# A change to a kernel

A Trainium2 kernel in raw Bass. Each change is traced through the code before it is run; then its result is given, and at the end why.

## The inputs

From the reference program:

~~~python
D_MODEL = 1024
BATCH = 1
SEQ = 256
DEPTH = 1
DEC_BATCH = 8
DEC_SEQ = 4
PAST_LEN = 1024
PAGE_SIZE = 128
MIX_W = D_MODEL
POOL_W = MIX_W // 2
POOL_WINDOWS = (2, 4, 8, 16)
N_POOL_GROUPS = 4
POOL_GW = POOL_W // N_POOL_GROUPS
POOL_STATE = 15
ATT_W = MIX_W - POOL_W
HEAD_DIM = 128
N_HEADS = ATT_W // HEAD_DIM
IDX_HEADS = 8
IDX_DIM = 64
TOPK_MAX = 256
ROPE_THETA = 10000.0
Q_BLOCK = 128
N_KEYS = 128
N_EXPERTS = N_KEYS * N_KEYS
PEER_HEADS = 8
PEER_TOPK = 16
PEER_QDIM = 256
PEER_HALF = PEER_QDIM // 2
PEER_BLOCK = 128
EPS = 1e-6
SPLIT_SIZES = (POOL_W, N_HEADS * HEAD_DIM, HEAD_DIM, HEAD_DIM, IDX_HEADS * IDX_DIM, IDX_DIM, IDX_HEADS)
IN_W = POOL_W + N_HEADS * HEAD_DIM + 2 * HEAD_DIM + IDX_HEADS * IDX_DIM + IDX_DIM + IDX_HEADS
kernel_name = "hybrid_pool_dsa_peer_step"
_drawn_inputs = setup_inputs
def setup_inputs(seed: int = 0) -> dict:
    key = jax.random.key(seed)
    ks = jax.random.split(key, 24)
    f32 = jnp.float32
    n_pages = PAST_LEN // PAGE_SIZE
    n_used = DEC_BATCH * n_pages
    n_pool = (n_used * 5 + 3) // 4
    nrm = lambda k, shape, s: jax.random.normal(k, shape, f32) * s
    perm = jax.random.permutation(ks[0], n_pool)[:n_used]
    return {
        "x_prompt": nrm(ks[1], (BATCH, SEQ, D_MODEL), 1.0),
        "x_sample": nrm(ks[2], (DEC_BATCH, DEC_SEQ, D_MODEL), 1.0),
        "cache_k": nrm(ks[3], (DEPTH, n_pool, PAGE_SIZE, HEAD_DIM), 1.0),
        "cache_v": nrm(ks[4], (DEPTH, n_pool, PAGE_SIZE, HEAD_DIM), 1.0),
        "cache_ik": nrm(ks[5], (DEPTH, n_pool, PAGE_SIZE, IDX_DIM), 1.0),
        "state_pool": nrm(ks[6], (DEPTH, DEC_BATCH, POOL_STATE, POOL_W), 1.0),
        "page_table": perm.reshape(DEC_BATCH, n_pages).astype(jnp.int32),
        "norm1_g": 1.0 + nrm(ks[7], (DEPTH, D_MODEL), 0.02),
        "w_in": nrm(ks[8], (DEPTH, D_MODEL, IN_W), D_MODEL ** -0.5),
        "q_norm_g": 1.0 + nrm(ks[9], (DEPTH, HEAD_DIM), 0.02),
        "k_norm_g": 1.0 + nrm(ks[10], (DEPTH, HEAD_DIM), 0.02),
        "w_pool": nrm(ks[11], (DEPTH, N_POOL_GROUPS, POOL_GW, POOL_GW), POOL_GW ** -0.5),
        "pool_scale": 1.0 + nrm(ks[12], (DEPTH, POOL_W), 0.1),
        "w_o": nrm(ks[13], (DEPTH, MIX_W, D_MODEL), MIX_W ** -0.5),
        "norm2_g": 1.0 + nrm(ks[14], (DEPTH, D_MODEL), 0.02),
        "w_pq": nrm(ks[15], (DEPTH, D_MODEL, PEER_HEADS * PEER_QDIM), D_MODEL ** -0.5),
        "sub_keys": nrm(ks[16], (DEPTH, PEER_HEADS, 2, N_KEYS, PEER_HALF), PEER_HALF ** -0.5),
        "expert_u": nrm(ks[17], (DEPTH, N_EXPERTS, D_MODEL), D_MODEL ** -0.5),
        "expert_v": nrm(ks[18], (DEPTH, N_EXPERTS, D_MODEL), 0.35),
    }
def setup_inputs(seed=0):
    import zlib
    import numpy as np
    out = dict(_drawn_inputs(seed))
    spreads = {}
    factors = {'q_norm_g': 5.968, 'norm2_g': 2.8}
    for name, (base, spread) in spreads.items():
        noise = np.random.default_rng([zlib.crc32(name.encode()), seed]).standard_normal(out[name].shape)
        drawn = base * np.exp(spread * noise) if base else spread * noise
        out[name] = __import__('jax').numpy.asarray(drawn.astype(out[name].dtype))
    for name, factor in factors.items():
        out[name] = (out[name] * factor).astype(out[name].dtype)
    return out
~~~

## The kernel

This version passes the check below. Parts that the changes do not touch are left out, as marked.

~~~python
from contextlib import ExitStack
import numpy as np
import concourse.bass as bass
from concourse import mybir
ALU = mybir.AluOpType
ACT = mybir.ActivationFunctionType
AX = mybir.AxisListType.X
F32 = mybir.dt.float32
F32R = mybir.dt.float32r
BF16 = mybir.dt.bfloat16
I32 = mybir.dt.int32
U32 = mybir.dt.uint32
P = 128
BANK = 512
EPS = 1e-6
THETA = 10000.0
NEG = -1e30
TAKEN = -3e38
WINDOWS = (2, 4, 8, 16)
def shape_constants(SEQ, DB, DS, PAST, NH, HD, IH, ID, NST):
    NT = SEQ + DB * DS
    pos = np.concatenate([np.arange(SEQ), np.tile(PAST + np.arange(DS), DB)]).astype(np.float32)
# ... lines 23 to 29 left out
    NW = len(WINDOWS)
# ... lines 31 to 57 left out
    iota = np.tile(np.arange(P, dtype=np.float32)[None], (P, 1))
    return dict(c_rope=rope, c_band=band, c_band_state=band_state, c_band_new=band_new, c_causal=causal,
                c_causal_new=causal_new, c_fold=fold, c_own=own, c_ident=np.eye(P, dtype=np.float32), c_iota=iota)
class Named(dict):
    def __init__(self, nc, ctx):
        self.nc, self.ctx = nc, ctx
    def __missing__(self, name):
        self[name] = self.ctx.enter_context(self.nc.semaphore(name))
        return self[name]
def hybrid_kernel(nc, x_prompt, x_sample, cache_k, cache_v, cache_ik, state_pool, page_table,
# ... lines 68 to 72 left out
    SEQ, D = x_prompt.shape[1:]
    DB, DS = x_sample.shape[:2]
    HD, ID = cache_k.shape[3], cache_ik.shape[3]
    PAGE = cache_k.shape[2]
    NPOOL = cache_k.shape[1]
    NPG = page_table.shape[1]
    PAST = NPG * PAGE
    NST, PW = state_pool.shape[2:]
    NG = w_pool.shape[1]
    NH = (D - PW) // HD
    RH = sub_keys.shape[1]
    NK = sub_keys.shape[3]
    IN_W = w_in.shape[2]
    IH = (IN_W - PW - NH * HD - 2 * HD - ID) // (ID + 1)
    TK = 16
    KC = D // P
    NS = DB * DS
    NT = SEQ + NS
    TILES = ((0, P), (P, P), (SEQ, NS))
    KEYS = PAST + DS
    KSEL_P = min(256, SEQ // 4)
    KSEL_S = min(256, KEYS // 4)
    SC = float(HD) ** -0.5
    RSLOTS = 2 * RH
    O_Q, O_K = PW, PW + NH * HD
    O_V = O_K + HD
    O_IQ = O_V + HD
    O_IK = O_IQ + IH * ID
    O_IW = O_IK + ID
# ... lines 102 to 104 left out
    psum = ctx.enter_context(nc.psum_tensor("psum", [P, 8, BANK], F32))
    base = (nc.sbuf_base + 63) // 64 * 64
    WORDS = (nc.sbuf_usable_end // 4) - base // 4 - 8
    high = [0]
    def at(name, off, shape, dt=F32):
        n = int(np.prod(shape[1:])) * (2 if dt == BF16 else 4)
        assert off * 4 + n <= WORDS * 4, (name, off, n, WORDS)
        high[0] = max(high[0], off * 4 + n)
        return nc.alloc_sbuf_tensor_at(name, shape, dt, offset=base + off * 4)
    cur = [0]
    def take(name, shape, dt=F32):
        n = (int(np.prod(shape[1:])) * (2 if dt == BF16 else 4) + 31) // 32 * 8
        t = at(name, cur[0], shape, dt)
        cur[0] += n
        return t
    ident = take("ident", [P, P])
    iota16 = take("iota16", [P, P], BF16)
    gains = take("gains", [P, 2 * KC + NG])
    NU = NK
    iT = take("iT", [P, NT], BF16)
    jT = take("jT", [P, NT], BF16)
    w3 = take("w3", [P, 3, NT], BF16)
    small = take("small", [P, 64])
    top8 = take("top8", [P, 8])
    F0 = cur[0]
# ... lines 130 to 138 left out
    cur[0] = W1
# ... lines 140 to 152 left out
    cur[0] = Z0
# ... lines 154 to 208 left out
    sr = at("sr", Z0, [P, 2, RSLOTS, NK])
    assert Z0 + 2 * RSLOTS * NK <= A0
    cur[0] = W1
    hit = take("hit", [P, TK, RH * TK], BF16)
    picked = take("picked", [P, TK, RH * TK], BF16)
    half_sum = take("half_sum", [P, TK // 2, RH * TK], BF16)
    ranks = take("ranks", [P, TK, RH * TK], BF16)
    cand = take("cand", [P, 2, 2, TK, TK])
    sib = take("sib", [P, 3, RSLOTS, TK], BF16)
    KEPT = cur[0]
    slots = take("slots", [P, 3, 3, RH, TK])
    wT = take("wT", [P, NT])
    w_rest = take("w_rest", [P, NT])
    KEPT_END = cur[0]
    assert cur[0] <= Z0
    cur[0] = Z0 + 2 * RSLOTS * NK
    sv = take("sv", [P, 3, RSLOTS, TK])
    fv = take("fv", [P, 3, RH, TK])
    fab = take("fab", [P, 2, RH * TK], U32)
    assert cur[0] <= A0
    cur[0] = A0 + RSLOTS * NK
    q_ring = take("q_ring", [P, 2, NT])
    si = take("si", [P, 3, RSLOTS, TK], U32)
    fi = take("fi", [P, 3, RH, TK], U32)
    assert cur[0] <= A1
    cur[0] = A2
    rwork = take("rwork", [P, 2, 4, NK])
    sr_s = take("sr_s", [P, 4, NK])
    fabb = take("fabb", [P, 2, RH * TK], BF16)
    ssum = take("ssum", [P, RH])
    ROUTE_END = cur[0]
    cur[0] = F0
    RING = 4
    store = take("store", [P, NU, NT])
# ... lines 243 to 246 left out
    NB = 4
    ag_hi = at("ag_hi", cur[0], [P, RING, NT], F32R)
    ag_lo = at("ag_lo", cur[0] + RING * NT, [P, 2, NT], F32R)
    j_hot = take("j_hot", [P, 2, NB, P], BF16)
    i_hot = take("i_hot", [P, 2, NB, 3, NU], BF16)
    x_res = at("x_res", cur[0], [P, KC, NT])
    h_hi = take("h_hi", [P, KC, NT], F32R)
    h_lo = take("h_lo", [P, KC, NT], F32R)
    x1_save = nc.dram_tensor("x1_save", [P, KC, NT], F32, kind="Internal").ap()
    S = Named(nc, ctx)
    w_in_ring = [ctx.enter_context(nc.semaphore(f"w_in_ring{i}")) for i in range(RING)]
    def bc(ap, axis, n):
        a = ap.unsqueeze(axis)
        shape = list(a.shape)
        shape[axis] = n
        return a.to_broadcast(shape)
    EXP_AT = 16
    SLOTS_AT = 28
    G_AT = 36
    G_STEPS = NT // NB
    G_END = G_AT + G_STEPS
    LAST = 2 * NU
# ... lines 269 to 287 left out
    ZQ = IN_W // 4
    ORDER = (2, 0, 1)
    def page_loads(eng, first, cache, dst, width, sem, pages_n):
        with eng.Fori(0, pages_n // 4) as i:
            pg = [eng.value_load(pages[0:1, bass.ds(4 * i + (first + u), 1)], min_val=0, max_val=NPOOL - 1)
                  for u in range(4)]
            for u in range(4):
                eng.dma_start(dst[:, bass.ds((4 * i + (first + u)) * width, width)],
                              cache[0, bass.ds(pg[u], 1), :, :].rearrange("a p d -> (a p) d")).then_inc(sem, 16)
    def ik_loads(eng, g, half):
        page_loads(eng, (4 * g + 2 * half) * NPG, cache_ik, ik_cache[:].rearrange("p b n d -> p (b n d)"), ID,
                   S[f"ik_in{g}"], 2 * NPG)
    def rs_copy(act, copy, q4):
        act.wait_ge(S["rs_psum"], 4 * q4 + 4)
        for t in range(2):
            a = copy(sr[:, t, 4 * q4:4 * q4 + 4, :].rearrange("p a b -> p (a b)"), psum[:, 4 + t, :])
        if q4 == 3:
            a = copy(sr_s[:].rearrange("p a b -> p (a b)"), psum[:, 6, :])
        a.then_inc(S["rs_copied"], 1)
    with nc.Block() as block:
        @block.sync
        def _(sp):
# ... lines 310 to 323 left out
            for outs, col, w in ((( k_prompt, k_sample), O_K, HD), ((v_prompt, v_sample), O_V, HD),
                                 ((ik_prompt, ik_sample), O_IK, ID)):
                for t, (t0, n) in enumerate(TILES):
                    dst = outs[0][0, 0, t0:t0 + n, :] if t < 2 else outs[1][0].rearrange("b s d -> (b s) d")
                    sp.dma_start(dst, z[0:n, t, col:col + w]).then_inc(S["rows_out"], 16)
            sp.dma_start(pool_prompt[0, 0], z[P - NST:P, 1, 0:PW]).then_inc(S["rows_out"], 16)
            for b in range(DB):
# ... lines 331 to 345 left out
            sp.dma_start(x1_save, xT[:]).then_inc(S["x1_saved"], 16)
            def load_u(row, slot):
                sp.dma_start(w_raw[:, slot], expert_ut[bass.ds(row, 1)].rearrange("a p c j -> p (a c) j")
                             ).then_inc(w_in_ring[slot], 16)
            def load_v(row, slot):
                sp.dma_start(w_raw[:, slot].rearrange("p c j -> p (c j)"),
                             v_rows[bass.ds(row, 1)].rearrange("a p d -> (a p) d")).then_inc(w_in_ring[slot], 16)
            sp.wait_ge(S["h2_ready"], KC)
            for s in range(RING):
# ... lines 355 to 359 left out
            with sp.Fori(0, NU // RING) as m:
                for s in range(RING):
                    sp.wait_ge(S["prod_done"], RING * m + (NU + s - RING + 1))
                    load_v(RING * m + s, s)
            sp.dma_start(x_res[:], x1_save).then_inc(S["x_res_in"], 16)
# ... lines 365 to 369 left out
        def _(pe):
            def tr(out, in_):
                n = in_.shape[0]
                return pe.transpose(out, in_, ident[0:n, 0:n])
# ... lines 374 to 407 left out
            def step_idx(b):
                if b % 4 == 0:
                    pe.wait_ge(S[f"ik_in{b // 4}"], 16 * 4 * NPG)
                if b >= 2:
                    pe.wait_ge(S["ikT_odd" if b % 2 else "ikT_even"], b // 2)
                for n in range(NPG):
                    mm = tr(psum[0:ID, 4 + 2 * (b % 2) + n // 4, (n % 4) * P:(n % 4 + 1) * P], ik_cache[:, b, n, :])
                mm.then_inc(S["ikT_psum"], 1)
            def scores_s(g, q, keys, new, bank0):
                for lo, w, bank in ((0, BANK, 0), (BANK, BANK, 1), (PAST, DS, 2)):
                    for j in range(4):
                        k = new(4 * g + j) if lo == PAST else keys(j)[:, lo:lo + w]
                        mm = pe.matmul(psum[32 * j:32 * j + 32, bank0 + bank, 0:w],
                                       q[:, 4 * g + j].rearrange("p h s -> p (h s)"), k, start=True, stop=True,
                                       skip_group_check=True, tile_position=(0, 32 * j))
                return mm
# ... lines 424 to 549 left out
            for g in range(2):
# ... lines 551 to 553 left out
                for n in range(NPG):
                    tr(psum[:, 4 + n // 4, (n % 4) * P:(n % 4 + 1) * P], log_s[:, g, n * P:(n + 1) * P])
                tr(psum[0:NS, 6 + g, P:2 * P], pnew[:, g, :]).then_inc(S["sT_psum"], 1)
            pe.wait_ge(S["v_in"], 16 * DB * NPG)
            for g in range(2):
# ... lines 559 to 567 left out
            for g in range(2):
                pe.wait_ge(S["ys_rows_copied"], g + 1)
                tr(psum[:, 2 + g, 0:P], ys_rows[:, g, :]).then_inc(S["ysT_psum"], 1)
            pe.wait_ge(S["ys_copied"], 2)
            W4 = D // 4
# ... lines 573 to 617 left out
            for r in range(RSLOTS):
                if r + 1 < RSLOTS:
                    rq(r + 1)
                rs(r)
            def prod_u(s, n, free=True):
                pe.wait_ge(S["w_hi_ready"], n + 1)
                pe.wait_ge(S["w_lo_ready"], n + 1)
                if free:
                    pe.wait_ge(S["act_free"], n - 3)
                i = 0
                for c in range(KC):
                    for a, b in ((w_hi, h_hi), (w_hi, h_lo), (w_lo, h_hi)):
                        mm = pe.matmul(psum[:, 2 + s, 0:NT], a[:, s, c, :], b[:, c, :],
                                       start=(i == 0), stop=(i == 3 * KC - 1))
                        i += 1
                mm.then_inc(S["prod_done"], 1)
            def spread(s, k, free=True):
                pe.wait_ge(S["hot_ready"], k + 1)
                if free:
                    pe.wait_ge(S["g_done"], k - 1)
                for b in range(NB):
                    for a in range(3):
                        mm = pe.matmul(psum[:, 6 + s % 2, b * NU:(b + 1) * NU], j_hot[:, s % 2, b, :],
                                       i_hot[:, s % 2, b, a, :], start=(a == 0), stop=(a == 2),
                                       skip_group_check=True)
                mm.then_inc(S["g_psum"], 1)
            pe.wait_ge(S["h_split_lo"], 1)
            for s in range(RING):
# ... lines 646 to 650 left out
                    prod_u(s, RING * m + s)
            for t in range(3):
                pe.wait_ge(S["slots_ready"], t + 1)
                if t:
                    pe.wait_ge(S["slots_copied"], t)
                m = P if t < 2 else 2 * TK
                for a in range(3):
                    mm = tr(psum[0:m, 7, a * P:(a + 1) * P],
                            slots[:, t, a].rearrange("p h k -> p (h k)")[:, 0:m])
                mm.then_inc(S["slots_psum"], 1)
            with pe.Fori(SLOTS_AT // RING, G_AT // RING) as m:
                for s in range(RING):
                    prod_u(s, RING * m + s)
            pe.wait_ge(S["slots_copied"], 3)
            for s in range(RING):
                prod_u(s, G_AT + s)
# ... lines 667 to 674 left out
            def prod_v(s, v, first=False, last=False):
                pe.wait_ge(S["w_hi_ready"], v + (NU + 1))
                pe.wait_ge(S["w_lo_ready"], v + (NU + 1))
                pe.wait_ge(S["ag_hi_ready"], v + 1)
                pe.wait_ge(S["ag_lo_ready"], v + 1)
                for c in range(KC):
                    if first and c == 0:
                        pe.wait_ge(S["g_done"], G_STEPS)
                    if first and c >= 4:
                        pe.wait_ge(S["act_free"], NU + (c - 7))
                    i = 0
                    for a, b in ((w_hi, ag_hi[:, s, :]), (w_hi, ag_lo[:, s % 2, :]), (w_lo, ag_hi[:, s, :])):
# ... lines 687 to 700 left out
        def _(act):
            def copy(out, in_):
                return act.activation(out, in_, ACT.Copy)
# ... lines 704 to 713 left out
            def head_root(i, n):
                act.wait_ge(S["head_var"], i + 1)
                act.activation(small[0:n, 16:16 + NH + 1], small[0:n, 8:8 + NH + 1], ACT.Sqrt
                               ).then_inc(S["head_root"], 1)
# ... lines 718 to 721 left out
            def copy_z(t):
                act.wait_ge(S["z_done"], t + 2)
                for j in range(4):
                    w = min(BANK, IN_W - BANK * j)
                    a = copy(z[:, t, BANK * j:BANK * j + w], psum[:, 4 - 4 * t + j, 0:w])
                a.then_inc(S["z_copied"], 1)
            def copy_ikT(b):
                act.wait_ge(S["ikT_psum"], b + 1)
                copy(ikT[:, b, :], psum[0:ID, 4:6, :].rearrange("p a b -> p (a b)")).then_inc(S["ikT_even"], 1)
# ... lines 731 to 844 left out
            act.wait_ge(S["rows_out"], 16 * (9 + 1 + DB))
            def split_w(s, q, n, free=True):
                act.wait_ge(w_in_ring[s], 16 * q)
                if free:
                    act.wait_ge(S["prod_done"], n - 3)
                copy(w_hi[:, s], w_raw[:, s]).then_inc(S["w_hi_ready"], 1)
# ... lines 851 to 859 left out
            rs_copy(act, copy, 3)
            def next_w(s, m, n, free=True):
                split_w((s + 3) % RING, m + (1 if s == 0 else 2), n + 3, free)
            def ahead(m, s, free=True):
                n = RING * m + s
                act.wait_ge(S["prod_done"], n + 1)
                act.activation(store[:, bass.ds(n, 1)].rearrange("p a t -> p (a t)"), psum[:, 2 + s, 0:NT], ACT.Gelu
                               ).then_inc(S["act_free"], 1)
                next_w(s, m, n, free)
            def gated(m, s):
                n = RING * m + s
                act.wait_ge(S["prod_done"], n + 1)
                act.activation(psum[:, 2 + s, 0:NT], psum[:, 2 + s, 0:NT], ACT.Gelu).then_inc(S["act_ready"], 1)
                next_w(s, m, n)
            for s in range(RING):
                ahead(0, s, s > 0)
            with act.Fori(1, EXP_AT // RING) as m:
                for s in range(RING):
                    ahead(m, s)
            act.wait_ge(S["rexp_in"], 3)
            for t in range(3):
                H = RH if t < 2 else 2
# ... lines 882 to 887 left out
            for t in range(3):
                act.wait_ge(S["slots_psum"], t + 1)
                if t < 2:
                    for i, dst in enumerate((iT, jT, wT)):
                        a = copy(dst[:, t * P:(t + 1) * P], psum[:, 7, i * P:(i + 1) * P])
                else:
                    for j in range(4):
                        for i, dst in enumerate((iT, jT, wT)):
                            a = copy(dst[32 * j:32 * j + 32, SEQ:NT],
                                     psum[0:32, 7, i * P + 32 * j:i * P + 32 * j + 32])
                a.then_inc(S["slots_copied"], 1)
            with act.Fori(SLOTS_AT // RING, G_AT // RING) as m:
                for s in range(RING):
                    ahead(m, s)
            with act.Fori(G_AT // RING, NU // RING - 1) as m:
                for s in range(RING):
                    gated(m, s)
            def high_ag(s, v, free=True):
                if free:
                    act.wait_ge(S["prod_done"], v + (NU - 3))
                copy(ag_hi[:, s, :], store[:, bass.ds(v, 1)].rearrange("p a t -> p (a t)")
                     ).then_inc(S["ag_hi_ready"], 1)
            for s in range(RING):
                gated(NU // RING - 1, s)
                if s >= 2:
                    act.wait_ge(S["g_done"], G_STEPS)
                    high_ag(s - 2, s - 2, False)
            act.wait_ge(S["act_free"], NU)
            for s in range(RING):
                high_ag((s + 2) % RING, s + 2, s >= 2)
# ... lines 918 to 929 left out
        def _(pool):
            steps = [0]
            def settle(ins):
                steps[0] += 1
                ins.then_inc(S["pool_step"], 1)
                pool.wait_ge(S["pool_step"], steps[0])
            pool.memset(ones[:, :], 1.0).then_inc(S["ones_set"], 1)
            for dst, src in gain_loads:
                pool.dma_start(dst, src).then_inc(S["gains_in"], 16)
            for dst, src in early_loads:
                pool.dma_start(dst, src).then_inc(S["consts_in"], 16)
            pool.wait_ge(S["consts_in"], 16 * len(early_loads))
            for i, t in enumerate(ORDER):
# ... lines 943 to 967 left out
            pool.wait_ge(S["h_split"], 1)
            pool.tensor_tensor(h_lo[:], h2[:], h_hi[:].bitcast(F32), ALU.subtract).then_inc(S["h_split_lo"], 1)
            def low_w(s, n):
                pool.wait_ge(S["w_hi_ready"], n + 1)
                pool.tensor_tensor(w_lo[:, s], w_raw[:, s], w_hi[:, s].bitcast(F32), ALU.subtract
                                   ).then_inc(S["w_lo_ready"], 1)
# ... lines 974 to 977 left out
        def _(dve):
            steps = [0]
            def settle(ins):
                steps[0] += 1
                ins.then_inc(S["dve_step"], 1)
                dve.wait_ge(S["dve_step"], steps[0])
            def inverse_mean(out, in_, n, half):
                settle(dve.tensor_scalar(out, in_, 1.0 / n, EPS, ALU.mult, ALU.add))
                dve.reciprocal(out, out).then_inc(half, 1)
            dve.wait_ge(S["ssq_done"], 1)
            inverse_mean(rstd_b[:, :], psum[:, 4, 0:NT], D, S["rstd_half"])
            dve.wait_ge(S["consts_in"], 16 * len(early_loads))
            dve.tensor_copy(iota16[:, :], iota[:, :]).then_inc(S["iota16_ready"], 1)
# ... lines 991 to 1016 left out
            def take_top(score, work, rounds):
                best = top8[0:score.shape[0], :]
                for r in rounds:
                    left = score if r == 0 else work
                    settle(dve.max(best, left))
                    settle(dve.match_replace(work, best, left, TAKEN))
# ... lines 1023 to 1050 left out
            def max_p(t):
                dve.wait_ge(S["log_p_psum"], t + 1)
                settle(dve.tensor_reduce(small[:, 24:28],
                                         psum[:, 2 - 2 * t:4 - 2 * t, :].rearrange("p a (h k) -> p (a h) k", h=2),
                                         AX, ALU.max))
                dve.tensor_scalar(small[:, 28:32], small[:, 24:28], -SC, None, ALU.mult).then_inc(S["p_max"], 1)
            def norm_p(t):
                dve.wait_ge(S["p_exp"], t + 1)
                settle(dve.reciprocal(small[:, 36:40], small[:, 32:36]))
                dve.tensor_tensor(prob_p[:], prob_p[:], bc(small[:, 36:40], 2, SEQ), ALU.mult
                                  ).then_inc(S["p_norm"], 1)
            def add_wo(c):
                dve.wait_ge(S["wo_psum"], c + 1)
                dve.tensor_tensor(xT[:, c, 0:SEQ], xT[:, c, 0:SEQ], psum[:, c % 4, 0:SEQ], ALU.add
                                  ).then_inc(S["x1_prompt"], 1)
# ... lines 1066 to 1078 left out
            dve.scalar_tensor_tensor(bias_s[:, PAST:KEYS], work_s[:, PAST:KEYS], NEG, causal_new[:, :], ALU.mult,
                                     ALU.add).then_inc(S["bias_s_ready"], 1)
            for g in range(2):
                dve.wait_ge(S["spread_psum"], g + 1)
# ... lines 1083 to 1089 left out
            for g in range(2):
# ... lines 1091 to 1093 left out
                dve.tensor_tensor(pnew[:, g, :].rearrange("p (b s) -> p b s", b=DB), bc(own[:, g, :], 2, DS),
                                  bc(log_s[:, g, PAST:KEYS], 1, DB), ALU.mult).then_inc(S["pnew_ready"], 1)
            dve.wait_ge(S["wo_sT_psum"], 1)
            x_s = xT[:, :, SEQ:NT].rearrange("p (j a) t -> p j a t", a=2)
            for a in range(2):
                ins = dve.tensor_tensor(x_s[:, :, a], x_s[:, :, a],
                                        psum[:, 5, a * P:(a + 1) * P].rearrange("p (j t) -> p j t", j=4), ALU.add)
            ins.then_inc(S["x1_ready"], 1)
            dve.wait_ge(S["ssq2_done"], 1)
            inverse_mean(rstd_b[:, :], psum[:, 4, 0:NT], D, S["rstd2_half"])
            dve.wait_ge(S["rstd2_root"], 1)
            for c in range(KC):
                dve.scalar_tensor_tensor(h2[:, c, :], xT[:, c, :], gains[:, KC + c:KC + c + 1], rstd_a[:, :],
                                         ALU.mult, ALU.mult).then_inc(S["h2_ready"], 1)
            def best16(tiles, values, places, left, sources):
                items = [(t, i) for t in tiles for i in range(len(sources[t]))]
                for t, i in items:
# ... lines 1111 to 1121 left out
                settle(ins)
            def route(tiles, h0, blocks):
                four, two = range(2 * h0, 2 * h0 + 4), (h0, h0 + 1)
                slot = {t: i for i, t in enumerate(tiles)}
                best16(tiles, {t: [sv[:, t, r] for r in four] for t in tiles},
                       {t: [si[:, t, r] for r in four] for t in tiles},
                       {t: [rwork[:, slot[t], i] for i in range(4)] for t in tiles}, blocks)
                for t in tiles:
                    for i, h in enumerate(two):
                        ins = dve.tensor_tensor(cand[:, slot[t], i], bc(sv[:, t, 2 * h], 2, TK),
                                                bc(sv[:, t, 2 * h + 1], 1, TK), ALU.add)
                settle(ins)
                sums = cand[:].rearrange("p t h a b -> p t h (a b)")
                left = rwork[:].rearrange("p t (h b) k -> p t h (b k)", h=2)
                best16(tiles, {t: [fv[:, t, h] for h in two] for t in tiles},
                       {t: [fi[:, t, h] for h in two] for t in tiles},
                       {t: [left[:, slot[t], i] for i in range(2)] for t in tiles},
                       {t: [sums[:, slot[t], i] for i in range(2)] for t in tiles})
            dve.wait_ge(S["iota16_ready"], 1)
            dve.tensor_copy(ranks[:], bc(iota16[:, 0:TK], 2, RH * TK))
            for q4 in range(4):
                dve.wait_ge(S["rs_copied"], q4 + 1)
                route((0, 1), 2 * q4, {t: [sr[:, t, 4 * q4 + i, :] for i in range(4)] for t in range(2)})
            route((2,), 0, {2: [sr_s[:, i, :] for i in range(4)]})
            for t in range(3):
                H = RH if t < 2 else 2
                ins = dve.tensor_tensor(slots[:, t, 2, 0:H], fv[:, t, 0:H], fv[:, t, 0:H, 0:1].to_broadcast([P, H, TK]),
                                        ALU.subtract)
                ins.then_inc(S["rexp_in"], 1)
                dve.tensor_copy(sib[:, t, 0:2 * H], si[:, t, 0:2 * H])
            def look_up(t, c):
                H = RH if t < 2 else 2
                n = H * TK
                settle(dve.tensor_tensor(hit[:, :, 0:n], ranks[:, :, 0:n], bc(fabb[:, c, 0:n], 1, TK), ALU.is_equal))
                ranks_of = sib[:, t, 0:2 * H, :].rearrange("p (h c) a -> p c a h", c=2)
                settle(dve.tensor_tensor(picked[:, :, 0:n].rearrange("p a (h k) -> p a h k", k=TK),
                                         hit[:, :, 0:n].rearrange("p a (h k) -> p a h k", k=TK),
                                         bc(ranks_of[:, c], 3, TK), ALU.mult))
                settle(dve.tensor_tensor(half_sum[:, :, 0:n], picked[:, 0:8, 0:n], picked[:, 8:16, 0:n], ALU.add))
                settle(dve.tensor_tensor(half_sum[:, 0:4, 0:n], half_sum[:, 0:4, 0:n], half_sum[:, 4:8, 0:n], ALU.add))
                settle(dve.tensor_tensor(half_sum[:, 0:2, 0:n], half_sum[:, 0:2, 0:n], half_sum[:, 2:4, 0:n], ALU.add))
                settle(dve.tensor_tensor(slots[:, t, c].rearrange("p h k -> p (h k)")[:, 0:n], half_sum[:, 0, 0:n],
                                         half_sum[:, 1, 0:n], ALU.add))
            for t in range(3):
                H = RH if t < 2 else 2
                n = H * TK
                f = fi[:, t].rearrange("p h k -> p (h k)")[:, 0:n]
                dve.tensor_scalar(fab[:, 0, 0:n], f, 4, None, ALU.logical_shift_right)
                settle(dve.tensor_scalar(fab[:, 1, 0:n], f, TK - 1, None, ALU.bitwise_and))
                settle(dve.tensor_copy(fabb[:, :, 0:n], fab[:, :, 0:n]))
                look_up(t, 0)
                look_up(t, 1)
                if t == 0:
                    dve.wait_ge(S["rexp_out"], 1)
                settle(dve.tensor_reduce(ssum[:, 0:H], slots[:, t, 2, 0:H], AX, ALU.add))
                settle(dve.reciprocal(ssum[:, 0:H], ssum[:, 0:H]))
                dve.tensor_tensor(slots[:, t, 2, 0:H], slots[:, t, 2, 0:H], bc(ssum[:, 0:H], 2, TK), ALU.mult
                                  ).then_inc(S["slots_ready"], 1)
            flat = store[:].rearrange("p n t -> p (n t)")
            dve.wait_ge(S["slots_ready"], 3)
            dve.memset(flat[:, G_AT * NT:KEPT - F0], 1.0)
            dve.memset(flat[:, KEPT_END - F0:NU * NT], 1.0)
            dve.wait_ge(S["slots_copied"], 3)
            settle(dve.tensor_copy(w3[:, 0, :], wT[:, :]))
            settle(dve.tensor_tensor(w_rest[:, :], wT[:, :], w3[:, 0, :], ALU.subtract))
            settle(dve.tensor_copy(w3[:, 1, :], w_rest[:, :]))
            settle(dve.tensor_tensor(w3[:, 2, :], w_rest[:, :], w3[:, 1, :], ALU.subtract))
            settle(dve.memset(flat[:, KEPT - F0:KEPT_END - F0], 1.0))
            def hots(s, token, free=None):
                if free is not None:
                    dve.wait_ge(S["g_psum"], free)
                for b in range(NB):
                    dve.tensor_scalar(j_hot[:, s % 2, b, :], iota16[:, :], jT[:, bass.ds(token + b, 1)], None,
                                      ALU.is_equal)
                    for a in range(3):
                        ins = dve.tensor_scalar(i_hot[:, s % 2, b, a, :], iota16[:, :], iT[:, bass.ds(token + b, 1)],
                                                w3[:, a, bass.ds(token + b, 1)], ALU.is_equal, ALU.mult)
                ins.then_inc(S["hot_ready"], 1)
            def gate(s, n, steps=None):
                dve.wait_ge(S["act_ready"], n - (G_AT - 1))
                if steps is not None:
                    dve.wait_ge(S["g_done"], steps)
                row = store[:, bass.ds(n, 1)].rearrange("p a t -> p (a t)")
                dve.tensor_tensor(row, psum[:, 2 + s, 0:NT], row, ALU.mult).then_inc(S["act_free"], 1)
            def weigh(s, k, token, tiles):
                dve.wait_ge(S["g_psum"], k + 1)
                dve.wait_ge(S["act_free"], tiles)
                part = store[:, :, bass.ds(token, NB)]
                dve.tensor_tensor(part, psum[:, 6 + s % 2, :].rearrange("p (b i) -> p i b", i=NU), part, ALU.mult
                                  ).then_inc(S["g_done"], 1)
            hots(0, 0)
            hots(1, NB)
            weigh(0, 0, 0, G_AT)
            for s in range(1, RING):
                hots(s + 1, NB * (s + 1), s)
                gate(s - 1, G_AT + s - 1, s)
                weigh(s, s, NB * s, G_AT + s)
            with dve.Fori(G_AT // RING + 1, G_END // RING - 1) as m:
                for s in range(RING):
                    k = RING * m + (s - G_AT)
                    hots(s + 1, NB * RING * m + NB * (s + 1 - G_AT), k)
                    gate((s - 1) % RING, RING * m + (s - 1), k)
                    weigh(s, k, NB * RING * m + NB * (s - G_AT), RING * m + s)
            for s in range(RING):
                k = G_STEPS - RING + s
                if s < RING - 1:
                    hots(s + 1, NB * (k + 1), k)
                gate((s - 1) % RING, G_END - RING + s - 1, k)
                weigh(s, k, NB * k, G_END - RING + s)
            gate(RING - 1, G_END - 1, G_STEPS)
            with dve.Fori(G_END // RING, NU // RING - 1) as m:
                for s in range(RING):
                    gate(s, RING * m + s)
            def low_ag(s, v, free=True):
                dve.wait_ge(S["ag_hi_ready"], v + 1)
                if free:
                    dve.wait_ge(S["prod_done"], v + (NU - 1))
                dve.tensor_tensor(ag_lo[:, s % 2, :],
                                  store[:, bass.ds(v, 1)].rearrange("p a t -> p (a t)"),
                                  ag_hi[:, s, :].bitcast(F32), ALU.subtract).then_inc(S["ag_lo_ready"], 1)
            for s in range(RING):
                gate(s, NU - RING + s)
                if s >= 2:
                    low_ag(s - 2, s - 2, False)
            for s in range(2, RING):
# ... lines 1247 to 1256 left out
_INS = ["x_prompt", "x_sample", "cache_k", "cache_v", "cache_ik", "state_pool", "page_table", "norm1_g", "w_in",
        "q_norm_g", "k_norm_g", "w_pool", "pool_scale", "w_o", "norm2_g", "w_pq", "sub_keys", "expert_u", "expert_v"]
def kernel(**inputs):
# ... lines 1260 to 1264 left out
    D = u.shape[2]
    a["expert_ut"] = np.ascontiguousarray(u.reshape(-1, P, D // P, P).transpose(0, 3, 2, 1))
    _, SEQ, D = a["x_prompt"].shape
    DB, DS, _ = a["x_sample"].shape
    HD, ID = a["cache_k"].shape[3], a["cache_ik"].shape[3]
    NST, PW = a["state_pool"].shape[2:]
    IH = (a["w_in"].shape[2] - PW - (D - PW) - 2 * HD - ID) // (ID + 1)
    PAST = a["page_table"].shape[1] * a["cache_k"].shape[2]
# ... lines 1273 to 1277 left out
    args = {n: nc.dram_tensor(n, v.shape, mybir.dt.from_np(v.dtype), kind="ExternalInput").ap() for n, v in a.items()}
    for n, shape in outs:
        args[n] = nc.dram_tensor(n, shape, F32, kind="ExternalOutput").ap()
# ... lines 1281 to 1285 left out
~~~

## The check

Each version is built for the chip and then run in the instruction-level simulator with its race detector on. The run must end, and the outputs must be finite and agree with the reference within bounds. A version can fail by a data race, a semaphore race, a deadlock, NaN or inf, wrong values, a read of memory that it has not written, or a refusal by the build. The simulator fills memory that was never written with NaN and refuses most reads of bytes that still belong to an earlier tile. The race detector takes semaphore waits and drains, with what follows from them, as order. Queue order serves between TensorE's matmuls and transposes, except in the row-tile case below; on another engine it does not order a compute instruction's write after an earlier compute instruction's read, whatever the distance. It also counts as data races, when nothing orders them, two engines on one PSUM bank and 32-partition quadrant, reads included; two matmuls from different row tiles of one tiling mode into one bank and quadrant; and two Pool instructions in which different Q7 cores both read or both write the same 16 partitions, the cores being counted from each operand's start partition. A wait on an engine's compute instruction covers its earlier compute instructions. Most reads of SBUF or PSUM bytes last written under another tensor's name are refused, padding included.

## Change 1, to the kernel above

~~~diff
--- before.py
+++ after.py
@@ -121,9 +121,9 @@
     iota16 = take("iota16", [P, P], BF16)
     gains = take("gains", [P, 2 * KC + NG])
     NU = NK
-    iT = take("iT", [P, NT], BF16)
-    jT = take("jT", [P, NT], BF16)
-    w3 = take("w3", [P, 3, NT], BF16)
+    iT = take("iT", [P, NT])
+    jT = take("jT", [P, NT])
+    wT = take("wT", [P, NT])
     small = take("small", [P, 64])
     top8 = take("top8", [P, 8])
     F0 = cur[0]
@@ -209,22 +209,14 @@
     sr = at("sr", Z0, [P, 2, RSLOTS, NK])
     assert Z0 + 2 * RSLOTS * NK <= A0
     cur[0] = W1
-    hit = take("hit", [P, TK, RH * TK], BF16)
-    picked = take("picked", [P, TK, RH * TK], BF16)
-    half_sum = take("half_sum", [P, TK // 2, RH * TK], BF16)
-    ranks = take("ranks", [P, TK, RH * TK], BF16)
+    hit = take("hit", [P, RH * TK, TK], BF16)
+    picked = take("picked", [P, RH * TK, TK])
     cand = take("cand", [P, 2, 2, TK, TK])
-    sib = take("sib", [P, 3, RSLOTS, TK], BF16)
-    KEPT = cur[0]
     slots = take("slots", [P, 3, 3, RH, TK])
-    wT = take("wT", [P, NT])
-    w_rest = take("w_rest", [P, NT])
-    KEPT_END = cur[0]
     assert cur[0] <= Z0
     cur[0] = Z0 + 2 * RSLOTS * NK
     sv = take("sv", [P, 3, RSLOTS, TK])
     fv = take("fv", [P, 3, RH, TK])
-    fab = take("fab", [P, 2, RH * TK], U32)
     assert cur[0] <= A0
     cur[0] = A0 + RSLOTS * NK
     q_ring = take("q_ring", [P, 2, NT])
@@ -234,8 +226,6 @@
     cur[0] = A2
     rwork = take("rwork", [P, 2, 4, NK])
     sr_s = take("sr_s", [P, 4, NK])
-    fabb = take("fabb", [P, 2, RH * TK], BF16)
-    ssum = take("ssum", [P, RH])
     ROUTE_END = cur[0]
     cur[0] = F0
     RING = 4
@@ -247,11 +237,18 @@
     NB = 4
     ag_hi = at("ag_hi", cur[0], [P, RING, NT], F32R)
     ag_lo = at("ag_lo", cur[0] + RING * NT, [P, 2, NT], F32R)
-    j_hot = take("j_hot", [P, 2, NB, P], BF16)
-    i_hot = take("i_hot", [P, 2, NB, 3, NU], BF16)
+    j_hot = take("j_hot", [P, 2, NB, P])
+    i_hot = take("i_hot", [P, 2, NB, NU])
     x_res = at("x_res", cur[0], [P, KC, NT])
     h_hi = take("h_hi", [P, KC, NT], F32R)
     h_lo = take("h_lo", [P, KC, NT], F32R)
+    iota_ps = psum[:, 0, 0:P]
+    fab_ps = psum[:, 0, P:P + 2 * RH * TK].rearrange("p (c n) -> p c n", c=2)
+    top_ps = psum[:, 0, 3 * P:3 * P + 3 * RH].rearrange("p (t h) -> p t h", t=3)
+    sum_ps = psum[:, 0, 3 * P + 3 * RH:3 * P + 6 * RH].rearrange("p (t h) -> p t h", t=3)
+    sib_ps = psum[:, 1, 0:RSLOTS * TK].rearrange("p (r a) -> p r a", a=TK)
+    fab_int = psum[:, 6, 0:2 * RH * TK].bitcast(U32).rearrange("p (c n) -> p c n", c=2)
+    eq_ps = psum[:, 1, :].rearrange("p (b i) -> p b i", b=NB)
     x1_save = nc.dram_tensor("x1_save", [P, KC, NT], F32, kind="Internal").ap()
     S = Named(nc, ctx)
     w_in_ring = [ctx.enter_context(nc.semaphore(f"w_in_ring{i}")) for i in range(RING)]
@@ -261,8 +258,9 @@
         shape[axis] = n
         return a.to_broadcast(shape)
     EXP_AT = 16
-    SLOTS_AT = 28
-    G_AT = 36
+    SLOT_BANKS = (7, 6, 1)
+    SLOTS_AT = 24
+    G_AT = 32
     G_STEPS = NT // NB
     G_END = G_AT + G_STEPS
     LAST = 2 * NU
@@ -297,6 +295,8 @@
     def ik_loads(eng, g, half):
         page_loads(eng, (4 * g + 2 * half) * NPG, cache_ik, ik_cache[:].rearrange("p b n d -> p (b n d)"), ID,
                    S[f"ik_in{g}"], 2 * NPG)
+    def weighed(k):
+        return min(NB * (k + 1), NT)
     def rs_copy(act, copy, q4):
         act.wait_ge(S["rs_psum"], 4 * q4 + 4)
         for t in range(2):
@@ -636,10 +636,8 @@
                 if free:
                     pe.wait_ge(S["g_done"], k - 1)
                 for b in range(NB):
-                    for a in range(3):
-                        mm = pe.matmul(psum[:, 6 + s % 2, b * NU:(b + 1) * NU], j_hot[:, s % 2, b, :],
-                                       i_hot[:, s % 2, b, a, :], start=(a == 0), stop=(a == 2),
-                                       skip_group_check=True)
+                    mm = pe.matmul(psum[:, 6 + s % 2, b * NU:(b + 1) * NU], j_hot[:, s % 2, b, :],
+                                   i_hot[:, s % 2, b, :], start=True, stop=True, skip_group_check=True)
                 mm.then_inc(S["g_psum"], 1)
             pe.wait_ge(S["h_split_lo"], 1)
             for s in range(RING):
@@ -651,11 +649,9 @@
                     prod_u(s, RING * m + s)
             for t in range(3):
                 pe.wait_ge(S["slots_ready"], t + 1)
-                if t:
-                    pe.wait_ge(S["slots_copied"], t)
                 m = P if t < 2 else 2 * TK
                 for a in range(3):
-                    mm = tr(psum[0:m, 7, a * P:(a + 1) * P],
+                    mm = tr(psum[0:m, SLOT_BANKS[t], a * P:(a + 1) * P],
                             slots[:, t, a].rearrange("p h k -> p (h k)")[:, 0:m])
                 mm.then_inc(S["slots_psum"], 1)
             with pe.Fori(SLOTS_AT // RING, G_AT // RING) as m:
@@ -866,10 +862,13 @@
                 act.activation(store[:, bass.ds(n, 1)].rearrange("p a t -> p (a t)"), psum[:, 2 + s, 0:NT], ACT.Gelu
                                ).then_inc(S["act_free"], 1)
                 next_w(s, m, n, free)
-            def gated(m, s):
+            def gated(m, s, done=NT):
                 n = RING * m + s
                 act.wait_ge(S["prod_done"], n + 1)
-                act.activation(psum[:, 2 + s, 0:NT], psum[:, 2 + s, 0:NT], ACT.Gelu).then_inc(S["act_ready"], 1)
+                a = act.activation(psum[:, 2 + s, 0:done], psum[:, 2 + s, 0:done], ACT.Gelu)
+                if done < NT:
+                    a = act.activation(store[:, n, done:NT], psum[:, 2 + s, done:NT], ACT.Gelu)
+                a.then_inc(S["act_ready"], 1)
                 next_w(s, m, n)
             for s in range(RING):
                 ahead(0, s, s > 0)
@@ -889,17 +888,19 @@
                 act.wait_ge(S["slots_psum"], t + 1)
                 if t < 2:
                     for i, dst in enumerate((iT, jT, wT)):
-                        a = copy(dst[:, t * P:(t + 1) * P], psum[:, 7, i * P:(i + 1) * P])
+                        a = copy(dst[:, t * P:(t + 1) * P], psum[:, SLOT_BANKS[t], i * P:(i + 1) * P])
                 else:
                     for j in range(4):
                         for i, dst in enumerate((iT, jT, wT)):
                             a = copy(dst[32 * j:32 * j + 32, SEQ:NT],
-                                     psum[0:32, 7, i * P + 32 * j:i * P + 32 * j + 32])
+                                     psum[0:32, SLOT_BANKS[t], i * P + 32 * j:i * P + 32 * j + 32])
                 a.then_inc(S["slots_copied"], 1)
             with act.Fori(SLOTS_AT // RING, G_AT // RING) as m:
                 for s in range(RING):
                     ahead(m, s)
-            with act.Fori(G_AT // RING, NU // RING - 1) as m:
+            for k in range(G_STEPS):
+                gated((G_AT + k) // RING, k % RING, weighed(k))
+            with act.Fori(G_END // RING, NU // RING - 1) as m:
                 for s in range(RING):
                     gated(m, s)
             def high_ag(s, v, free=True):
@@ -1137,101 +1138,83 @@
                        {t: [fi[:, t, h] for h in two] for t in tiles},
                        {t: [left[:, slot[t], i] for i in range(2)] for t in tiles},
                        {t: [sums[:, slot[t], i] for i in range(2)] for t in tiles})
-            dve.wait_ge(S["iota16_ready"], 1)
-            dve.tensor_copy(ranks[:], bc(iota16[:, 0:TK], 2, RH * TK))
             for q4 in range(4):
                 dve.wait_ge(S["rs_copied"], q4 + 1)
                 route((0, 1), 2 * q4, {t: [sr[:, t, 4 * q4 + i, :] for i in range(4)] for t in range(2)})
             route((2,), 0, {2: [sr_s[:, i, :] for i in range(4)]})
+            dve.wait_ge(S["iota16_ready"], 1)
+            dve.tensor_copy(iota_ps, iota16[:, :])
+            settle(dve.tensor_copy(top_ps, fv[:, :, :, 0]))
             for t in range(3):
                 H = RH if t < 2 else 2
-                ins = dve.tensor_tensor(slots[:, t, 2, 0:H], fv[:, t, 0:H], fv[:, t, 0:H, 0:1].to_broadcast([P, H, TK]),
-                                        ALU.subtract)
-                ins.then_inc(S["rexp_in"], 1)
-                dve.tensor_copy(sib[:, t, 0:2 * H], si[:, t, 0:2 * H])
+                dve.tensor_tensor(slots[:, t, 2, 0:H], fv[:, t, 0:H], bc(top_ps[:, t, 0:H], 2, TK), ALU.subtract
+                                  ).then_inc(S["rexp_in"], 1)
             def look_up(t, c):
                 H = RH if t < 2 else 2
                 n = H * TK
-                settle(dve.tensor_tensor(hit[:, :, 0:n], ranks[:, :, 0:n], bc(fabb[:, c, 0:n], 1, TK), ALU.is_equal))
-                ranks_of = sib[:, t, 0:2 * H, :].rearrange("p (h c) a -> p c a h", c=2)
-                settle(dve.tensor_tensor(picked[:, :, 0:n].rearrange("p a (h k) -> p a h k", k=TK),
-                                         hit[:, :, 0:n].rearrange("p a (h k) -> p a h k", k=TK),
-                                         bc(ranks_of[:, c], 3, TK), ALU.mult))
-                settle(dve.tensor_tensor(half_sum[:, :, 0:n], picked[:, 0:8, 0:n], picked[:, 8:16, 0:n], ALU.add))
-                settle(dve.tensor_tensor(half_sum[:, 0:4, 0:n], half_sum[:, 0:4, 0:n], half_sum[:, 4:8, 0:n], ALU.add))
-                settle(dve.tensor_tensor(half_sum[:, 0:2, 0:n], half_sum[:, 0:2, 0:n], half_sum[:, 2:4, 0:n], ALU.add))
-                settle(dve.tensor_tensor(slots[:, t, c].rearrange("p h k -> p (h k)")[:, 0:n], half_sum[:, 0, 0:n],
-                                         half_sum[:, 1, 0:n], ALU.add))
+                settle(dve.tensor_tensor(hit[:, 0:n, :], bc(iota16[:, 0:TK], 1, n), bc(fab_ps[:, c, 0:n], 2, TK),
+                                         ALU.is_equal))
+                ranks_of = sib_ps[:, 0:2 * H, :].rearrange("p (h c) a -> p c h a", c=2)
+                settle(dve.tensor_tensor(picked[:, 0:n, :].rearrange("p (h k) a -> p h k a", k=TK),
+                                         hit[:, 0:n, :].rearrange("p (h k) a -> p h k a", k=TK),
+                                         bc(ranks_of[:, c], 2, TK), ALU.mult))
+                settle(dve.tensor_reduce(slots[:, t, c].rearrange("p h k -> p (h k)")[:, 0:n], picked[:, 0:n, :],
+                                         AX, ALU.add))
             for t in range(3):
                 H = RH if t < 2 else 2
                 n = H * TK
                 f = fi[:, t].rearrange("p h k -> p (h k)")[:, 0:n]
-                dve.tensor_scalar(fab[:, 0, 0:n], f, 4, None, ALU.logical_shift_right)
-                settle(dve.tensor_scalar(fab[:, 1, 0:n], f, TK - 1, None, ALU.bitwise_and))
-                settle(dve.tensor_copy(fabb[:, :, 0:n], fab[:, :, 0:n]))
+                dve.tensor_copy(sib_ps[:, 0:2 * H], si[:, t, 0:2 * H])
+                dve.tensor_scalar(fab_int[:, 0, 0:n], f, 4, None, ALU.logical_shift_right)
+                settle(dve.tensor_scalar(fab_int[:, 1, 0:n], f, TK - 1, None, ALU.bitwise_and))
+                settle(dve.tensor_copy(fab_ps[:, :, 0:n], fab_int[:, :, 0:n]))
                 look_up(t, 0)
                 look_up(t, 1)
                 if t == 0:
                     dve.wait_ge(S["rexp_out"], 1)
-                settle(dve.tensor_reduce(ssum[:, 0:H], slots[:, t, 2, 0:H], AX, ALU.add))
-                settle(dve.reciprocal(ssum[:, 0:H], ssum[:, 0:H]))
-                dve.tensor_tensor(slots[:, t, 2, 0:H], slots[:, t, 2, 0:H], bc(ssum[:, 0:H], 2, TK), ALU.mult
+                settle(dve.tensor_reduce(sum_ps[:, t, 0:H], slots[:, t, 2, 0:H], AX, ALU.add))
+                settle(dve.reciprocal(sum_ps[:, t, 0:H], sum_ps[:, t, 0:H]))
+                dve.tensor_tensor(slots[:, t, 2, 0:H], slots[:, t, 2, 0:H], bc(sum_ps[:, t, 0:H], 2, TK), ALU.mult
                                   ).then_inc(S["slots_ready"], 1)
-            flat = store[:].rearrange("p n t -> p (n t)")
-            dve.wait_ge(S["slots_ready"], 3)
-            dve.memset(flat[:, G_AT * NT:KEPT - F0], 1.0)
-            dve.memset(flat[:, KEPT_END - F0:NU * NT], 1.0)
             dve.wait_ge(S["slots_copied"], 3)
-            settle(dve.tensor_copy(w3[:, 0, :], wT[:, :]))
-            settle(dve.tensor_tensor(w_rest[:, :], wT[:, :], w3[:, 0, :], ALU.subtract))
-            settle(dve.tensor_copy(w3[:, 1, :], w_rest[:, :]))
-            settle(dve.tensor_tensor(w3[:, 2, :], w_rest[:, :], w3[:, 1, :], ALU.subtract))
-            settle(dve.memset(flat[:, KEPT - F0:KEPT_END - F0], 1.0))
-            def hots(s, token, free=None):
-                if free is not None:
-                    dve.wait_ge(S["g_psum"], free)
-                for b in range(NB):
-                    dve.tensor_scalar(j_hot[:, s % 2, b, :], iota16[:, :], jT[:, bass.ds(token + b, 1)], None,
-                                      ALU.is_equal)
-                    for a in range(3):
-                        ins = dve.tensor_scalar(i_hot[:, s % 2, b, a, :], iota16[:, :], iT[:, bass.ds(token + b, 1)],
-                                                w3[:, a, bass.ds(token + b, 1)], ALU.is_equal, ALU.mult)
-                ins.then_inc(S["hot_ready"], 1)
-            def gate(s, n, steps=None):
+            def hots(k):
+                token = slice(NB * k, NB * (k + 1))
+                if k:
+                    dve.wait_ge(S["hot_ready"], k)
+                if k >= 2:
+                    dve.wait_ge(S["g_psum"], k - 1)
+                dve.tensor_tensor(eq_ps, bc(iota_ps, 1, NB), bc(iT[:, token], 2, NU), ALU.is_equal
+                                  ).then_inc(S["eq_ready"], 1)
+                dve.tensor_tensor(j_hot[:, k % 2], bc(iota_ps, 1, NB), bc(jT[:, token], 2, P), ALU.is_equal)
+                dve.wait_ge(S["eq_ready"], k + 1)
+                dve.tensor_tensor(i_hot[:, k % 2], eq_ps, bc(wT[:, token], 2, NU), ALU.mult
+                                  ).then_inc(S["hot_ready"], 1)
+            def gate(s, n, steps, done=NT):
                 dve.wait_ge(S["act_ready"], n - (G_AT - 1))
-                if steps is not None:
-                    dve.wait_ge(S["g_done"], steps)
-                row = store[:, bass.ds(n, 1)].rearrange("p a t -> p (a t)")
-                dve.tensor_tensor(row, psum[:, 2 + s, 0:NT], row, ALU.mult).then_inc(S["act_free"], 1)
-            def weigh(s, k, token, tiles):
+                dve.wait_ge(S["g_done"], steps)
+                row = store[:, bass.ds(n, 1)].rearrange("p a t -> p (a t)")[:, 0:done]
+                dve.tensor_tensor(row, psum[:, 2 + s, 0:done], row, ALU.mult).then_inc(S["act_free"], 1)
+            def weigh(k):
+                n = G_AT + k
                 dve.wait_ge(S["g_psum"], k + 1)
-                dve.wait_ge(S["act_free"], tiles)
-                part = store[:, :, bass.ds(token, NB)]
-                dve.tensor_tensor(part, psum[:, 6 + s % 2, :].rearrange("p (b i) -> p i b", i=NU), part, ALU.mult
-                                  ).then_inc(S["g_done"], 1)
-            hots(0, 0)
-            hots(1, NB)
-            weigh(0, 0, 0, G_AT)
-            for s in range(1, RING):
-                hots(s + 1, NB * (s + 1), s)
-                gate(s - 1, G_AT + s - 1, s)
-                weigh(s, s, NB * s, G_AT + s)
-            with dve.Fori(G_AT // RING + 1, G_END // RING - 1) as m:
-                for s in range(RING):
-                    k = RING * m + (s - G_AT)
-                    hots(s + 1, NB * RING * m + NB * (s + 1 - G_AT), k)
-                    gate((s - 1) % RING, RING * m + (s - 1), k)
-                    weigh(s, k, NB * RING * m + NB * (s - G_AT), RING * m + s)
-            for s in range(RING):
-                k = G_STEPS - RING + s
-                if s < RING - 1:
-                    hots(s + 1, NB * (k + 1), k)
-                gate((s - 1) % RING, G_END - RING + s - 1, k)
-                weigh(s, k, NB * k, G_END - RING + s)
+                if k == 0:
+                    dve.wait_ge(S["act_free"], n)
+                g = psum[:, 6 + k % 2, :].rearrange("p (b i) -> p i b", i=NU)
+                part = store[:, :, NB * k:NB * (k + 1)]
+                dve.tensor_copy(part[:, n:NU], g[:, n:NU])
+                dve.tensor_tensor(part[:, 0:n], g[:, 0:n], part[:, 0:n], ALU.mult).then_inc(S["g_done"], 1)
+            hots(0)
+            for k in range(G_STEPS):
+                n = G_AT + k
+                if k + 1 < G_STEPS:
+                    hots(k + 1)
+                if k:
+                    gate((n - 1) % RING, n - 1, k, weighed(k - 1))
+                weigh(k)
             gate(RING - 1, G_END - 1, G_STEPS)
             with dve.Fori(G_END // RING, NU // RING - 1) as m:
                 for s in range(RING):
-                    gate(s, RING * m + s)
+                    gate(s, RING * m + s, G_STEPS)
             def low_ag(s, v, free=True):
                 dve.wait_ge(S["ag_hi_ready"], v + 1)
                 if free:
@@ -1240,7 +1223,7 @@
                                   store[:, bass.ds(v, 1)].rearrange("p a t -> p (a t)"),
                                   ag_hi[:, s, :].bitcast(F32), ALU.subtract).then_inc(S["ag_lo_ready"], 1)
             for s in range(RING):
-                gate(s, NU - RING + s)
+                gate(s, NU - RING + s, G_STEPS)
                 if s >= 2:
                     low_ag(s - 2, s - 2, False)
             for s in range(2, RING):
~~~

### Trace

1. The diff, hunk by hunk.
 - `iT`, `jT`, `wT` become persistent F32 `[P, NT]`; `w3` goes.
 - Route scratch: `hit` and `picked` are re-laid, `picked` as F32; `half_sum`, `ranks`, `sib`, `w_rest`, `fab`, `fabb`, `ssum` go.
 - `j_hot` and `i_hot` become F32, the latter with one part instead of three.
 - PSUM views: bank 0 (`iota_ps`, `fab_ps`, `top_ps`, `sum_ps`), bank 1 (`sib_ps`, `eq_ps`), bank 6 (`fab_int`).
 - Constants: `SLOT_BANKS = (7, 6, 1)`, `SLOTS_AT = 24`, `G_AT = 32`; helper `weighed`.
 - PE: `spread` uses one matmul per token; slot transposes use three banks and lose the `slots_copied` wait.
 - ACT: `gated` takes `done` and writes the tail to `store`; slot copies read `SLOT_BANKS[t]`; the gated loop is unrolled over `G_STEPS`.
 - DVE: look-up, softmax sum, `hots`, `gate` and `weigh` are rewritten; the memsets of `store` to 1.0 go.

2. Space. Persistent words go from 144+144+432 = 720 to 3·288 = 864, a growth of 576 bytes. `j_hot` grows by 2048 bytes and `i_hot` shrinks by 2048. The W1 scratch shrinks: `picked` gains 4096, while `half_sum` and `ranks` alone release 6144. Lines 243 to 246 are left out, so the total cannot be formed. This leaves a small open risk of a refusal at `assert off * 4 + n <= WORDS * 4`.

3. Operand legality. The Trainium skill's PSUM page allows a VectorE instruction at most one tensor input from PSUM, and 4-byte writes. The two-input instructions pair as follows: `iota16` with `fab_ps`, `hit` with `ranks_of`, `fv` with `top_ps`, `slots` with `sum_ps`, `iota_ps` with `iT` or `jT`, `eq_ps` with `wT`, `psum[:, 2 + s, 0:done]` with `row`, `g` with `part`. Each has one PSUM input. All PSUM outputs are F32 or U32. The views of a bank stay within its 512 columns: `sum_ps` ends at 384+48 = 432, `fab_int` ends at 256 and `eq_ps` at 512. These operands are legal.

4. Gate and weigh values. `G_STEPS = 72`, `G_END = 104`.
 - k=0: `weigh(0)` copies g into rows 32..127, tokens 0..3, and multiplies rows 0..31 after `act_free >= 32`.
 - ACT's `gated` for row 32 has done=4: psum columns 0..3 in place, and `store[:, 32, 4:288]` directly.
 - k=1: `gate` of row 32 with done=4 waits `act_ready >= 1` and `g_done >= 1`, then `weigh(1)` multiplies rows 0..32 at tokens 4..7, where row 32 holds ACT's gelu.
 - k=40: `gate` of row 71 covers tokens 0..159; `weigh(40)` multiplies rows 0..71 at tokens 160..163.
 - Last: `weigh(71)`, then `gate` of row 103 with done=288.
 - Rows 104..127 receive g for every token by copies and are gated whole.
 The product is right, and no row is read before its tokens are written as `store`, so the removed memsets leave no unwritten read.

5. Could ACT's tail write collide with DVE's `weigh`? For row 32+k ACT writes tokens from 4(k+1). `weigh(j)` with j ≤ k touches only tokens below that. `weigh(k+1)` follows `gate` of that row, whose `act_ready >= k+1` is raised by the second activation. Disjoint bytes before, a wait after.

6. `act_free` has two incrementers. ACT raises it to 32 in `ahead`; DVE's first `gate` comes after `weigh(0)`, which waited `act_free >= 32`. The order is fixed, so the removed later waits cause no semaphore race.

7. `store` lies over the route scratch. DVE's first writes to rows from 32 follow `dve.wait_ge(S["slots_copied"], 3)`. That follows ACT's `slots_psum` wait, the PE transposes and `slots_ready` 3, so DVE's last `slots` use is covered too. ACT's tail writes follow its own `slots_psum` wait for 3. Ordered.

8. `hots`. Step k waits `hot_ready >= k` before rewriting `eq_ps`, which covers the previous read of it, and `g_psum >= k-1` before rewriting slot k%2, which covers the matmuls of step k-2. The `eq_ready` wait orders the write of `eq_ps` before its read. Bank 1 held the t=2 transposes, and ACT's copies of them are covered by `slots_copied` 3. Clean.

9. Slot transposes against DVE's PSUM scratch, bank by bank. Before the change both lived apart: `fab` was in SBUF and the transposes in bank 7. Now `fab_int = psum[:, 6, 0:2 * RH * TK]` is written in every trip t by
 `dve.tensor_scalar(fab_int[:, 0, 0:n], f, 4, None, ALU.logical_shift_right)` and read by the copy to `fab_ps`.
 - t=0: DVE uses bank 6, then raises `slots_ready` to 1. PE transposes into bank 7 while DVE works on t=1 in banks 0, 1 and 6. No shared bank.
 - t=1: DVE uses bank 6, then raises `slots_ready` to 2. PE passes `pe.wait_ge(S["slots_ready"], 2)` and writes `SLOT_BANKS[1]` = bank 6, columns 0..383, partitions 0..127. ACT then reads the same columns after `slots_psum >= 2`.
 - t=2: DVE proceeds at once to `sib_ps`, then writes `fab_int` at bank 6, columns 0..31 and 128..159.
 Question: does anything hold DVE's t=2 writes until PE's transposes and ACT's copies of t=1 are finished? Between the `slots_ready` increment of t=1 and the t=2 writes DVE has no wait. The only wait on another engine inside the trip loop is `if t == 0: dve.wait_ge(S["rexp_out"], 1)`. The `slots_copied` 3 wait stands after the loop. The `settle` waits are on DVE's own semaphore. Nothing orders them.
 The columns overlap, all four quadrants overlap, and the engines differ: PE write against DVE write and read, and DVE write against ACT read. The PSUM page describes such simultaneous access to one bank and quadrant as a collision that the hardware does not arbitrate. The expert codes of tile 2, or of tile 1, could also be overwritten.

10. Bank 1 in the same manner. PE's t=2 transposes into bank 1 follow `slots_ready` 3, after the settled `look_up` reads of `sib_ps`. Ordered. Bank 7 is used by `spread` only after `hot_ready`, which follows `slots_copied` 3. Bank 6 after `rs_copy` is covered by `rs_copied` 4. Only the t=1/t=2 pair on bank 6 is open.

11. `spread` in F32. One matmul per token, `start=True`, each into its own 128 columns with no accumulation; indices up to 127 are exact in F32. The PE loop that calls it (lines 667 to 674) is left out, but its slots s%2 match k%2 since `G_AT` is a multiple of 4.

12. Weighing. The bank 6 conflict exists on every schedule as an unordered pair, since no wait path links DVE's t=2 scratch to the t=1 transposes or copies. Wrong values would be its consequence, met later than the detector's report. A space refusal is possible but has no printed line to show it. The forecast is a data race on PSUM bank 6.

Verdict before the run: it fails with a data race (chance of passing: 4 in 100).

### Result

The version read memory that it had not written, or went out of bounds.

~~~text
RuntimeError: Attempt to read data for sbuf tensor fv_129 (id: 86) accessed memory that's potentially conflicting with
  - z_75 (line 113, 
~~~

## Trying a fix

The message says that a read of `fv_129` meets bytes that still belong to `z_75`. Line 113 is named for `z_75`: the return of `at`. The rest is cut. For tile 2, `route((2,), 0, ...)` fills only heads 0 and 1 of `fv`. The added `settle(dve.tensor_copy(top_ps, fv[:, :, :, 0]))` reads all eight heads of all three tiles, so heads 2 to 7 of tile 2 are read unwritten; the old subtract stopped at `H`. A repair must copy only written heads, since filling `fv` would only mask it. No other printed scratch read passes its `H` or `n`. Step 9's bank 6 race remains behind this stop. `sib_ps` fills columns 0 to 255 of bank 1, so `fab_int` fits in 256 to 511, off the bank of tile 1's transposes.

~~~diff
--- before.py
+++ after.py
@@ -248,5 +248,5 @@
     sum_ps = psum[:, 0, 3 * P + 3 * RH:3 * P + 6 * RH].rearrange("p (t h) -> p t h", t=3)
     sib_ps = psum[:, 1, 0:RSLOTS * TK].rearrange("p (r a) -> p r a", a=TK)
-    fab_int = psum[:, 6, 0:2 * RH * TK].bitcast(U32).rearrange("p (c n) -> p c n", c=2)
+    fab_int = psum[:, 1, RSLOTS * TK:RSLOTS * TK + 2 * RH * TK].bitcast(U32).rearrange("p (c n) -> p c n", c=2)
     eq_ps = psum[:, 1, :].rearrange("p (b i) -> p b i", b=NB)
     x1_save = nc.dram_tensor("x1_save", [P, KC, NT], F32, kind="Internal").ap()
@@ -1145,5 +1145,6 @@
             dve.wait_ge(S["iota16_ready"], 1)
             dve.tensor_copy(iota_ps, iota16[:, :])
-            settle(dve.tensor_copy(top_ps, fv[:, :, :, 0]))
+            dve.tensor_copy(top_ps[:, 0:2], fv[:, 0:2, :, 0])
+            settle(dve.tensor_copy(top_ps[:, 2, 0:2], fv[:, 2, 0:2, 0]))
             for t in range(3):
                 H = RH if t < 2 else 2
~~~

The copies now read 16 written heads and 2 written heads, and the subtracts use exactly those. `fab_int` ends at column 512 of bank 1, which PE enters only after `slots_ready` 3, behind the settled reads; `eq_ps` comes after `slots_copied` 3. No wait is added, so no deadlock arises from the patch. The remaining risk is a later fault in the gated phase or in left-out bank uses that this early stop hid. Chance of passing: 79 in 100.

The patched version passed the check.

The run confirms that the two bounded copies remove the refused read. The try's "must copy only written heads" is stricter than the rule: writing heads 2 to 7 of tile 2 under the name `fv`, in order before the copy, would also meet it, since these entries are never used. The patch cures it. The move of `fab_int` was not tested alone, so it rests on the code, and the patched version was not run on a chip. The forecast's "PE enters only after `slots_ready` 3" holds for the slot transposes, but not for every PE use of bank 1: `copy_z` reads `psum[:, 4 - 4 * t + j, 0:w]`, which PE filled earlier and which includes bank 1 at t=1.

## Why change 1 failed

The rule is the check's: most reads of SBUF or PSUM bytes last written under another tensor's name are refused, and this copy's read is one of them. Before the change the subtract read `fv[:, t, 0:H, 0:1]`, with `H = 2` at t=2, so it never left the written heads. By the code a chip would not be harmed by this read: the stale values land in `top_ps[:, 2, 2:8]`, and only `top_ps[:, t, 0:H]` is used.

The trace in hindsight. No step visited the copy into `top_ps`. Step 3 paired `fv` with `top_ps` as operands without asking who fills `top_ps` and from what. Step 4 checked written-before-read only for `store`, and step 12 ranked without the copy. Comparing `fv[:, :, :, 0]` with the removed `fv[:, t, 0:H, 0:1]`, and with the single `route((2,), 0, ...)`, shows six unwritten entries among the 24 read.

Step 9's bank 6 finding holds in the printed code, and the Trainium skill's page "PSUM — Partial Sum Buffer" makes such a collision a chip fault. The run did not reach the point of reporting it, and none tested it alone. The patched version lacks it, since tile 1's transposes and `fab_int` no longer share a bank.

Step 12's error was to put bank 6 first: the `top_ps` copy stands before the loop over `fab_int` in DVE's program, so its refusal comes before any of those writes. Step 2's open space risk did not come about: the patch leaves the `take` lines unchanged and passed.

To carry over. When per-tile copies bounded by `H` are merged into one copy over the whole tensor, count the entries each tile actually has written. A stale entry last written under another tensor's name is still, for most reads, a refused read in this check, even if its value is unused.
